# A change to a kernel

A Trainium2 kernel in raw Bass. Each change is traced through the code before it is run; then its result is given, and at the end why.

## The inputs

From the reference program:

~~~python
D_MODEL = 1024
BATCH = 1
SEQ = 256
DEPTH = 1
PLE_DIM = 256
D_FF = 2816
MLA_HEADS = 8
MLA_NOPE = 64
MLA_ROPE = 32
MLA_QK = MLA_NOPE + MLA_ROPE
MLA_V = 64
MLA_Q_RANK = 256
MLA_KV_RANK = 128
ROPE_THETA = 10000.0
DIFF_HEADS = 4
DIFF_QK = 64
DIFF_V = 2 * DIFF_QK
MIX_WIDTH = MLA_HEADS * MLA_V + DIFF_HEADS * DIFF_V
IN_SIZES = (MLA_Q_RANK, MLA_KV_RANK, MLA_ROPE,
            DIFF_HEADS * 2 * DIFF_QK, DIFF_HEADS * 2 * DIFF_QK, DIFF_HEADS * DIFF_V)
N_IN = sum(IN_SIZES)
IN_OFFSETS = [int(v) for v in np.cumsum(IN_SIZES)[:-1]]
Q_BLOCK = 128
EPS = 1e-6
DEPTH_2 = 2
N_EVEN = (DEPTH_2 + 1) // 2
N_ODD = DEPTH_2 // 2
HG_HEADS = 4
HG_DK = 128
HG_DV = 128
HG_WIDTH = HG_HEADS * HG_DK
HG_CHUNK = 32
CV_CH = D_MODEL - HG_HEADS * HG_DV
CV_K = 31
IN_COLS = 4 * HG_WIDTH + 2 * CV_CH
POOL_WINDOWS = (2, 4, 8, 16)
POOL_GROUPS = len(POOL_WINDOWS)
POOL_CH = D_MODEL // POOL_GROUPS
MEM_LEN = 256
XA_HEADS = 4
XA_DH = D_MODEL // XA_HEADS
LN_EPS = 1e-5
RMS_EPS = 1e-6
def setup_inputs(seed=0):
    out = dict(first_inputs(seed))
    for name, value in second_inputs(seed + 1).items():
        if name != "x":
            out[name + "_2"] = value
    return out
def setup_inputs(seed=0):
    import zlib
    import numpy as np
    out = dict(_drawn_inputs(seed))
    spreads = {}
    factors = {'g_ffn1': 5.415,
     'g_mix': 3.133,
     'g_q_lat': 8.0,
     'g_kv_lat': 8.0,
     'g_mla_q': 8.0,
     'g_mla_k': 8.0,
     'g_diff_q': 6.005,
     'g_diff_k': 6.309,
     'g_diff_sub': 5.774,
     'g_ffn2': 7.943,
     'g_ple_in': 8.0,
     'b_ple_gate': 8.0,
     'g_ple_out': 6.263,
     'lb_param_2': 6.795,
     'mem_ln_g_2': 8.0,
     'mem_ln_b_2': 5.492,
     'hg_norm_g_2': 8.0,
     'cv_b_2': 64.0,
     'cv_ln_g_2': 64.0,
     'cv_ln_b_2': 64.0,
     'pool_scale_2': 8.0}
    for name, (base, spread) in spreads.items():
        noise = np.random.default_rng([zlib.crc32(name.encode()), seed]).standard_normal(out[name].shape)
        drawn = base * np.exp(spread * noise) if base else spread * noise
        out[name] = __import__('jax').numpy.asarray(drawn.astype(out[name].dtype))
    for name, factor in factors.items():
        out[name] = (out[name] * factor).astype(out[name].dtype)
    return out
~~~

## The kernel

This version passes the check below. Parts that the changes do not touch are left out, as marked.

~~~python
import math
from contextlib import ExitStack
import numpy as np
import concourse.bass as bass
from concourse import mybir
F32 = mybir.dt.float32
F32R = mybir.dt.float32r
I32 = mybir.dt.int32
ALU = mybir.AluOpType
ACT = mybir.ActivationFunctionType
AX_X = mybir.AxisListType.X
P = 128
S = 256
D = 1024
# ... lines 15 to 18 left out
MLA_HEADS, NOPE, ROPE, MLA_V = 8, 64, 32, 64
DIFF_HEADS, DIFF_QK, DIFF_V = 4, 64, 128
HG_HEADS, HG_CHUNK = 4, 32
NCHUNK = S // HG_CHUNK
# ... lines 23 to 25 left out
BAND = P + max(POOL_WINDOWS)
# ... lines 27 to 30 left out
SCALE_MLA = (NOPE + ROPE) ** -0.5
# ... lines 32 to 36 left out
BLK = TILES * P
# ... lines 38 to 40 left out
AHEAD = 2
LATER = RAW - 4
WARM = 10
HALF = D // 2
# ... lines 45 to 47 left out
def ffn_place(kind, n, i=0):
    if n == 0 and kind != "D":
        return i + (4 if kind == "U" else 0)
    if kind == "D":
        return 8 + 12 * n + 4 + i if n < 4 else 60 + i
    if n < 5:
        return 8 + 12 * (n - 1) + (8 if kind == "U" else 0) + i
    return 56 + i
FFN_END = ((4, 0, 0), (4, 1, 0), (5, 0, 0), (4, 0, 1), (4, 1, 1), (5, 0, 1))
LAT = Q_RANK + KV_RANK + ROPE
LAT_PARTS = ((0, Q_RANK), (Q_RANK, KV_RANK), (Q_RANK + KV_RANK, ROPE))
IN_ORDER = (("lat", 0), ("lat", 1), ("dq", 0), ("dq", 1), ("lat", 2), ("lat", 3), ("dq", 2), ("dq", 3),
            ("dk", 0), ("dk", 1), ("dk", 2), ("dk", 3))
QK = NOPE + ROPE
OUT_K = ((0, 1), (2, 4), (5, 6), (7, 3))
XA_OUT = ((0, 0), (0, 1), (1, 0), (0, 2), (0, 3), (1, 1), (1, 2), (1, 3))
AB_OUT = ((0, 0), (0, 1), (1, 0), (1, 1), (0, 2), (0, 3), (1, 2), (1, 3))
LAYOUT = [("ffn1", FFN_BLOCKS), ("w_in", 12), ("kvup", 1), ("w_dv", 4), ("mem0a", 2), ("qup", 2), ("mem0c", 14),
          ("w_out", 8), ("ffn2", 4), ("ple_proj", 2), ("ffn2b", FFN_BLOCKS - 4), ("mem1a", 2), ("ple_gate", 8), ("ab_in", 20), ("ab_g", 4), ("mem1b", 4), ("ab_out", 8), ("mem1c", 2), ("xa_q0", 8), ("xa_o0", 8),
          ("ffn3", FFN_BLOCKS - AHEAD), ("mem1d", 2), ("pool", 2), ("mem1e", 6),
          ("xa_q1", 8), ("xa_o1", 8), ("ffn4", FFN_BLOCKS - AHEAD)]
FIRST = {}
COUNT = dict(LAYOUT)
NB = 0
# ... lines 72 to 78 stand in the diff
FIRST_CUT = (0, FIRST_W + HALF, FIRST_W + BLK + 2 * S, FIRST_W + BLK + 6 * S)
def first_x(c):
    return 8 + c * S + (0 if c < 2 else BLK)
def loads_of(b):
    return 16 * (b // RAW + (1 if b % RAW else 0))
def split_of(b):
    return parts_of(b) + 1
def slot(b):
    return (parts_of(b) - 1) % RING
def slot_before(b):
    c = b - 1
    while c >= 0 and (c in WHOLE or parts_of(c) != parts_of(b) - RING):
        c -= 1
    return c
PRM = {}
NPRM = 0
for _name, _cols in [("g_ffn1", 8), ("g_mix", 8), ("g_q_lat", 2), ("g_kv_lat", 1), ("g_mla_q", 1), ("g_mla_k", 1),
                     ("g_diff_q", 1), ("g_diff_k", 1), ("lambda", 4), ("g_diff_sub", 1), ("g_ffn2", 8), ("g_ple_in", 8),
                     ("b_ple", 8), ("g_ple_out", 8), ("lb", 12), ("mem_g", 8), ("mem_b", 8), ("hg_g", 4), ("cv_b", 4),
                     ("cv_g", 4), ("cv_lnb", 4), ("rope_q", 2 * ROPE), ("rope_k", 2 * ROPE), ("ln_g", 48), ("ln_b", 48), ("cv_w", CC * CV_K)]:
    PRM[_name] = NPRM
# ... lines 100 to 106 stand in the diff
    c = np.zeros((P, NCST), np.float32)
    def put(name, a):
        c[:a.shape[0], CST[name]:CST[name] + a.shape[1]] = a
    p = np.arange(P)
# ... lines 111 to 117 stand in the diff
    ang = np.concatenate([ang, ang], 1).reshape(2, P, ROPE).transpose(1, 0, 2)
    sign = np.where(np.arange(ROPE) < ROPE // 2, -1.0, 1.0)
    put("rope", np.concatenate([np.cos(ang), np.sin(ang) * sign], 1).reshape(P, 4 * ROPE))
    dist = np.abs(p[:, None, None] + P * np.arange(2)[None, :, None] - np.arange(S)[None, None, :])
    put("dist", dist.reshape(P, 2 * S))
    s = np.zeros((32, 4, P))
    for h in range(4):
        s[2 * h, h, :64] = 1.0
        s[2 * h + 1, h, 64:] = 1.0
    put("spread", s.reshape(32, 4 * P))
    return c
def pool_bands():
    t, parts = np.arange(P)[:, None], []
    for w in POOL_WINDOWS:
        for first, n in ((0, BAND), (P, P)):
            s = np.arange(n)[None, :]
            inside = (t <= s) & (t > s - w)
            parts.append(inside / np.minimum(first + s + 1, w) - (t == s))
    return np.concatenate(parts, 1).astype(np.float32)
def build(nc, x_d, first_d, mem_d, pT, prm_d, id_d, cst_d, late_d, row_d, w_d, out):
    with ExitStack() as ctx:
        def sb(name, shape, dt=F32):
            return ctx.enter_context(nc.sbuf_tensor(name, shape, dt))
        def sem(name):
            return ctx.enter_context(nc.semaphore(name))
        PB = [ctx.enter_context(nc.psum_tensor(f"bank{i}", [P, 512], F32)) for i in range(8)]
# ... lines 144 to 165 left out
        small = sb("small", [P, 88])
        ARENA = 10368
        arena = sb("arena", [P, ARENA])
        mem_tok = kv_mem[:, 2, :].rearrange("p (t n) -> p t n", n=D)
        mem_n = kv_mem[:, 3, :].rearrange("p (t n) -> p t n", n=D)
        mem_f = kv_mem[:, 2, :].rearrange("p (c s) -> p c s", s=S)
        k_mem = [kv_mem[:, 2 * l, :].rearrange("p (c s) -> p c s", s=S) for l in range(2)]
        v_mem = [kv_mem[:, 2 * l + 1, :].rearrange("p (t n) -> p t n", n=D) for l in range(2)]
        sq_sum = [tokst[:, 4 * v:4 * v + 4] for v in range(4)]
        rs_tok = [tokst[:, 16 + 2 * v:18 + 2 * v] for v in range(4)]
        rs_var = tokst[:, 24:26]
        ln_bn = [tokst[:, 32 + 12 * t:44 + 12 * t] for t in range(2)]
        ln_mv = [tokst[:, 56 + 2 * t:58 + 2 * t] for t in range(2)]
        ln_var, ln_r, ln_m = (tokst[:, a:a + 2] for a in (60, 62, 64))
        ln_var_of = tokst[:, 56:60].rearrange("p (t k) -> p t k", k=2)[:, :, 1:2]
        minus_half = tokst[:, 68:76]
        neg_max = [small[:, 4 * k:4 * k + 4] for k in range(2)]
        row_sum = [small[:, 8 + 4 * k:12 + 4 * k] for k in range(2)]
        lam_e, lam_p, neg_lam = small[:, 16:18], small[:, 18:20], small[:, 20:21]
        g_q_scaled, g_sub_scaled = small[:, 21:22], small[:, 22:23]
        hg_over, pool_over = scaled[:, 0:4], scaled[:, 4:12]
        lb_e, lb_t, lower, upper = small[:, 28:40], small[:, 40:44], small[:, 44:48], small[:, 48:52]
        decay = small[:, 56:88]
        def col(name, k=0, n=1, rows=P):
# ... lines 190 to 196 stand in the diff
            return const(name, 30 - 2 * h, P, rows)
        def spread(h, n=P):
            return const("spread", h * P, n)
        def region(at, *shape):
            n = 1
            for k in shape:
                n *= k
            v = arena[:, at:at + n]
            assert at + n <= ARENA
            if len(shape) == 2:
                v = v.rearrange("p (a b) -> p a b", b=shape[1])
            if len(shape) == 3:
                v = v.rearrange("p (a b c) -> p a b c", b=shape[1], c=shape[2])
            return v, at + n
        q_mla, at = region(0, 8, S)
        k_mla, at = region(at, 8, S)
        v_mla, at = region(at, 2, 512)
        dq, at = region(at, 4, S)
        dk, at = region(at, 4, S)
        dv, at = region(at, 2, 512)
        lat_n, s4 = region(at, 2, LAT)
        sq_b, _ = region(s4, 2, 512)
        lat_sqs, _ = region(s4, 2, LAT)
        sq_q, _ = region(ARENA - 8 * 2 * QK, 2, 2, 4 * QK)
        d_out, _ = region(at, 4, S)
# ... lines 222 to 224 left out
        head_bias = [xs[:, 4:6, 1, :], xs[:, 6:8, 1, :], rlat[:, :].rearrange("p (t n) -> p t n", n=S), region(36 * S, 2, S)[0]]
        def diff_tok(k, t):
            return xs[:, 4 * k + 2 * t:4 * k + 2 * t + 2, 1, :]
        rope_cos = [rlat[:, 128 * k:128 * k + 64].rearrange("p (t n) -> p t n", n=ROPE) for k in range(2)]
        rope_sin = [rlat[:, 128 * k + 64:128 * k + 128].rearrange("p (t n) -> p t n", n=ROPE) for k in range(2)]
        lat_ss, lat_r, rms_e = rstd[:, 0:6], rstd[:, 8:14], rstd[:, 16:18]
        dq_ss, dq_r, dk_ss, dk_r, k_ss, k_r = (rstd[:, 32 + 16 * k:48 + 16 * k] for k in range(6))
        q_ss, q_r = rstd[:, 128:160], rstd[:, 160:208]
        mix_e = kv_mem[:, 2, :].rearrange("p (a b c) -> p a b c", b=2, c=S)
        mix_pt = kv_mem[:, 3, 0:4 * S].rearrange("p (a b c) -> p a b c", b=2, c=S)
        xa_e, at = region(8 * S, 4, 2, S)
        xa_pt, at = region(at, 2, 2, S)
        ahead_raw, _ = region(at, AHEAD, BLK)
        ahead_hi = [flat(h_hi[:, 4 * k:4 * k + 4, :]) for k in range(AHEAD)]
        ahead_lo = [flat(h_lo[:, 4 * k:4 * k + 4, :]) for k in range(AHEAD)]
        sg, _ = region(0, 2, 512)
        hf, _ = region(2 * 512, 2, 512)
        diag, at = region(4 * 512, 2, P)
        p_raw, at = region(at, 2, S)
        pp, at = region(at, 8, S)
        pp_sq, at = region(at, 8, S)
        gate, at = region(at, 8, S)
        UB = S + CV_K - 1
        NG = HG_HEADS * NCHUNK
        ub, at = region(0, CC, UB)
        conv, at = region(at, CC, S)
        ag, at = region(at, CC, S)
# ... lines 252 to 258 stand in the diff
        ho_sq_buf, _ = region(s1, 2, HALF)
        s2 = at
        hk, at = region(at, HG_HEADS, S)
        hq, at = region(at, HG_HEADS, S)
        hv, at = region(at, 2, 512)
        s3 = at
        kt, at = region(at, HG_HEADS, S)
        kend_t, _ = region(s3, 2, 512)
        hg, at = region(at, 2, HALF)
        ho_rc, ho_ss = rstd[:, 0:2 * HG_HEADS], rstd[:, 2 * HG_HEADS:4 * HG_HEADS]
        ho = flat(ag).rearrange("p (t n) -> p t n", n=HALF)
        state = [xs[:, 4 * k:4 * k + 4, 1, :].rearrange("p c (n v) -> p c n v", v=P) for k in range(2)]
        def state_of(h, n):
            return state[h % 2][:, n // 2, n % 2, :]
        xq = q_mla
        first, _ = region(18 * S, FIRST_CUT[-1])
        first_w = first[:, FIRST_W:FIRST_W + BLK]
        late, _ = region(28 * S, 4 * (BAND + P) + D)
        pool_gain = late[:, 4 * (BAND + P):]
        ln_rows = region(8 * S, 2, D)[0]
        y_mid, y_rows = (kv_mem[:, k, :].rearrange("p (t n) -> p t n", n=D) for k in range(2))
        def band(g, t):
            at = g * (BAND + P) + t * BAND
            return late[:, at:at + (P if t else BAND)]
# ... lines 283 to 308 left out
        e_ready, hk_ready = sems("e_ready hk_ready")
        sc_ps, sc_ready, kend_ps, kend_tr, ds_ps, st_ready, ho_ps, ho_sq, rooted, hy_t = sems(
            "sc_ps sc_ready kend_ps kend_tr ds_ps st_ready ho_ps ho_sq rooted hy_t")
# ... lines 312 to 322 left out
        FFN3, FFN4 = FIRST["ffn3"] - AHEAD, FIRST["ffn4"] - AHEAD
        AHEAD_AT = {FIRST["xa_q0"] + 4: (0, FIRST["mem1c"]), FIRST["xa_q1"] + 4: (1, FIRST["mem1e"])}
# ... lines 325 to 329 left out
        X_PART = [k for k, (a, b) in enumerate(XH_PART) for _ in range(a, b)]
# ... lines 331 to 334 left out
        Y_LAST = {v: [FIRST[name] + at for at in ats] for v, name, ats in (
            (1, "ffn1", (62, 65)), (2, "w_out", (3, 7)), (3, "ffn2b", (58, 61)))}
        MIX_READ = {c: FIRST["w_out"] + 5 + i for i, pair in enumerate(OUT_K) for c in pair}
        FREE = {1: FIRST["ffn1"] + 60, "mix": FIRST["mem0a"], 3: FIRST["ffn2b"] + 56, 4: FIRST["ab_in"],
                "hy": FIRST["mem1b"], "xo0": FIRST["xa_o0"], "xo1": FIRST["xa_o1"]}
# ... lines 340 to 342 left out
        Z_DONE = {v: (b0 + h0, b0 + last) for v, b0, h0, last in (
            (5, FIRST["ab_out"], 5, 7), (6, FIRST["xa_o0"], 4, 7), (7, FFN3, 62, 65), (9, FIRST["xa_o1"], 4, 7), (10, FFN4, 62, 65))}
# ... lines 345 to 357 left out
        Y_PARTS = ((0, slice(0, HALF)), (0, slice(HALF, D)), (1, slice(0, HALF)), (1, slice(HALF, D - S)), (1, slice(D - S, D)))
# ... lines 359 to 362 left out
        def half(bank, k):
            return PB[bank][:, (k % 2) * S:(k % 2) * S + S]
        def bc(ap, n):
            return ap.rearrange("p (o s) -> p o s", o=1).broadcast_to([ap.shape[0], n, ap.shape[1]])
# ... lines 367 to 386 left out
        def gain_of(b):
            h = b - FIRST["pool"]
# ... lines 389 to 398 left out
        def _(sp):
            for k in range(4):
                if k < 3:
                    cut = slice(*FIRST_CUT[k:k + 2])
# ... lines 403 to 405 left out
            for b in range(4, NB):
# ... lines 407 to 423 left out
                if b - LATER in (FIRST["ffn3"] + 6, FIRST["ffn4"] + 6):
                    l = 0 if b < FIRST["ffn4"] else 1
                    sp.wait_ge(t_ps, NH + XA_HEADS * (l + 1))
                    sp.dma_start(ln_rows, row_d[l]).then_inc(row_in, 16)
                if b - LATER == FIRST["ffn4"] + 24:
                    sp.wait_ge(xt_ready, XT[5] + 4)
                    sp.dma_start(ln_rows, row_d[2]).then_inc(row_in, 16)
                if b - LATER == FIRST["ffn3"] + 8:
                    sp.wait_ge(block_done, FIRST["xa_q0"])
                    sp.dma_start(late, late_d).then_inc(late_in, 16)
                if b - RAW in WHOLE:
# ... lines 435 to 443 left out
        def _(pool):
# ... lines 445 to 456 left out
            def distances(h):
                nc.gpsimd.tensor_scalar(head_bias[h], const("dist", 0, 2 * S).rearrange("p (t n) -> p t n", n=S),
# ... lines 459 to 471 left out
            nc.gpsimd.memset(flat(go_on).rearrange("p (g s) -> p g s", s=HG_CHUNK)[:, :, 0:1], 0.0).then_inc(ones_set, 1)
            pool.wait_ge(hk_ready, 2)
            nc.gpsimd.memset(sc[:, :, :], 0.0).then_inc(hk_ready, 1)
            root("ho", ho_rc, rv[:, 0:2 * HG_HEADS])
# ... lines 476 to 480 left out
            for b in range(FIRST["pool"], FIRST["pool"] + 2):
# ... lines 482 to 489 left out
        def _(act):
            nb = [0]
            def part_hi(b):
# ... lines 493 to 495 left out
                if FIRST["pool"] <= b < FIRST["pool"] + 2:
                    act.wait_ge(pool_w, b - FIRST["pool"] + 1)
                nc.scalar.activation(w_hi[:, slot(b), :], w_raw[:, b % RAW, :], ACT.Copy).then_inc(hi_ready, 1)
            def behind(b):
                if b + RING < NB and b + RING not in WHOLE:
# ... lines 501 to 523 left out
            def embedding(k):
                done(FIRST["ple_proj"] + k // 2)
                w = slice(2 * k, 2 * k + 2)
                nc.scalar.activation(flat(pp[:, w, :]), PB[PP_BANK[k]][:, :], ACT.Copy).then_inc(pp_evac, 1)
                nc.scalar.activation(flat(pp_sq[:, w, :]), PB[PP_BANK[k]][:, :], ACT.Square).then_inc(pp_sqr, 1)
            def memory_norm():
                act.wait_ge(mem_stat, 2)
                for t in range(2):
                    for h in range(2):
                        w = slice(h * HALF, (h + 1) * HALF)
# ... lines 534 to 540 left out
            def memory_hi():
                for k in range(4):
                    w = slice(2 * k, 2 * k + 2)
# ... lines 544 to 551 left out
            def token_ffn(f, b0):
# ... lines 553 to 585 left out
                if f == 1:
                    behind(FIRST["ple_proj"])
                    embedding(0)
                    embedding(1)
                    behind(FIRST["ple_proj"] + 1)
# ... lines 591 to 632 left out
            def ln_x(v, t, lo=0, hi=DC):
                s = slice(t * P, (t + 1) * P)
# ... lines 635 to 646 left out
            def ln_x_all(v, lo, hi):
                for k in range(lo, hi):
# ... lines 649 to 651 left out
                    w = slice(2 * k, 2 * k + 2)
# ... lines 653 to 683 left out
            def head_out(n, head):
# ... lines 685 to 690 left out
                elif kind == "mla":
                    if h == 0:
                        act.wait_ge(block_done, FREE["mix"])
                    r = slice(MLA_V * (h % 2), MLA_V * (h % 2) + MLA_V)
# ... lines 695 to 731 left out
            for k in range(2):
                act.wait_ge(first_in[k], 16)
                w = slice(k * HALF, (k + 1) * HALF)
# ... lines 735 to 747 left out
            token_ffn(0, FIRST["ffn1"])
# ... lines 749 to 752 left out
            for _ in range(4):
# ... lines 754 to 791 left out
            for _ in range(3):
# ... lines 793 to 845 left out
            token_ffn(1, FIRST["ffn2"])
# ... lines 847 to 859 left out
            ends = flat(bsum).rearrange("p (g s) -> p g s", s=HG_CHUNK)[:, :, HG_CHUNK - 1:HG_CHUNK]
            for n in range(20):
                b = FIRST["ab_in"] + n
# ... lines 863 to 865 left out
                if n == 12:
                    act.wait_ge(f_ready, HG_HEADS)
                    nc.scalar.activation(logf[:, :, :], logf[:, :, :], ACT.Ln).then_inc(logf_ready, 1)
                blk()
                if 8 <= n < 12:
                    h = n - 8
                    done(b)
                    nc.scalar.activation(kt[:, h, :], half(4 + n % 4, 0), ACT.Sigmoid).then_inc(f_sig, 1)
# ... lines 874 to 876 left out
                    nc.scalar.activation(logf[:, h, :], kt[:, h, :], ACT.Identity, scale=upper[:, h:h + 1],
                                         bias=lower[:, h:h + 1]).then_inc(f_ready, 1)
                    nc.scalar.activation(hk[:, h, :], hk[:, h, :], ACT.Copy, scale=upper[:, h:h + 1]).then_inc(k_ready, 1)
                if 12 <= n < 16:
                    done(b)
                    nc.scalar.activation(hq[:, n - 12, :], half(4 + n % 4, 0), ACT.Copy).then_inc(q_evac, 1)
                if n == 19:
                    done(b)
                    for t in range(2):
                        nc.scalar.activation(hv[:, t, :], PB[4 + t][:, :], ACT.Copy).then_inc(v_copy, 1)
                if n == 14:
                    act.wait_ge(b_ready, 1)
                    nc.scalar.activation(eb[:, :, :], bsum[:, :, :], ACT.Exp).then_inc(e_ready, 1)
                    nc.scalar.activation(kt[:, :, :], bsum[:, :, :], ACT.Exp, scale=-1.0).then_inc(e_ready, 1)
# ... lines 891 to 896 left out
            for h in range(HG_HEADS):
                if h == HG_HEADS - 2:
                    done(FIRST["ab_g"] + 3)
                    for t in range(2):
                        nc.scalar.activation(hg[:, t, :], PB[6 + t][:, :], ACT.Silu).then_inc(g_silu, 1)
                if h == HG_HEADS - 1:
# ... lines 903 to 906 left out
                for t in range(2):
                    w, k = slice(h * P, (h + 1) * P), 2 * h + t
                    nc.scalar.activation(ho_sq_buf[:, t, w], PB[4 + t][:, w], ACT.Square, accum_out=ho_ss[:, k:k + 1]).then_inc(ho_sq, 1)
                if 0 < h < HG_HEADS - 1:
# ... lines 911 to 917 left out
            for h in range(HG_HEADS):
# ... lines 919 to 975 left out
        def _(dve):
# ... lines 977 to 991 left out
            def behind(b):
                if b + RING < NB and b + RING not in WHOLE:
# ... lines 994 to 1007 left out
            def rsqrt_guess(y, v):
                t = rt[0:y.shape[0], 0:y.shape[1]]
                link(nc.vector.tensor_scalar(t.bitcast(I32), v.bitcast(I32), 1, None, ALU.logical_shift_right))
                link(nc.vector.tensor_scalar(y.bitcast(I32), t.bitcast(I32), -1.0, MAGIC, ALU.mult, ALU.add))
# ... lines 1012 to 1078 left out
            def memory_lo():
                for k in range(4):
                    w = slice(2 * k, 2 * k + 2)
                    dve.wait_ge(mem_hi, k + 1)
                    low(m_lo[:, w, :], mem_f[:, w, :], m_hi[:, w, :], mem_lo)
            def rope_tables():
                dve.wait_ge(cst_in, 16)
                for k, name in enumerate(("rope_q", "rope_k")):
                    for part, table in enumerate((rope_cos[k], rope_sin[k])):
                        mark(nc.vector.tensor_tensor(table, const("rope", 2 * ROPE * part, 2 * ROPE).rearrange("p (t n) -> p t n", n=ROPE),
                                                     bc(col(name, ROPE * part, ROPE), 2), ALU.mult))
# ... lines 1090 to 1108 left out
            def parameters():
# ... lines 1110 to 1116 left out
                nc.vector.tensor_tensor(lb_e.rearrange("p (r c) -> p r c", c=4), col("lb", 0, 12).rearrange("p (r c) -> p r c", c=4),
                                        bc(lb_t, 3), ALU.subtract).then_inc(lam_prod, 1)
# ... lines 1119 to 1122 left out
            def token_ffn(f, b0):
# ... lines 1124 to 1153 left out
                if f == 1:
                    behind(FIRST["ple_proj"])
                    behind(FIRST["ple_proj"] + 1)
# ... lines 1157 to 1221 left out
            def last_rows(t):
                for h in range(2):
                    w = slice(h * HALF, (h + 1) * HALF)
# ... lines 1225 to 1233 left out
            def residual_rows(f):
# ... lines 1235 to 1238 left out
                for x, (g, _) in parts:
                    mark(nc.vector.tensor_tensor(x, x, g, ALU.mult))
                settle()
                for x, (_, b) in parts:
# ... lines 1243 to 1267 left out
            def ln_lo(v, t, lo=0, hi=NX):
                s = slice(t * P, (t + 1) * P)
                for k in range(lo, hi):
                    c = slice(*XH_PART[k])
                    dve.wait_ge(xh_ready, XH[v] + NX * t + k + 1)
                    low(x_lo[:, c, s], xs[:, c, 0, s], x_hi[:, c, s], xl_ready)
            def ln_lo_all(v, lo, hi):
                for k in range(lo, hi):
                    c = slice(2 * k, 2 * k + 2)
# ... lines 1277 to 1317 left out
            def head_lo(n, head):
                kind, h, l = head
                o = PB[4 + n % 2]
                if kind == "mla":
                    r = slice(MLA_V * (h % 2), MLA_V * (h % 2) + MLA_V)
# ... lines 1323 to 1368 left out
            for k in range(2):
                w = slice(k * HALF, (k + 1) * HALF)
# ... lines 1371 to 1379 left out
            token_ffn(0, FIRST["ffn1"])
# ... lines 1381 to 1386 left out
            for _ in range(6):
                blk()
            dve.wait_ge(proj_sq, 6)
            for k, (_, n) in enumerate(LAT_PARTS):
# ... lines 1391 to 1428 left out
            R2 = ROPE // 2
            dve.wait_ge(lat_norm, 6)
            kr = lat_n[:, :, Q_RANK + KV_RANK:LAT]
            k_cos, k_sin = (rv[:, 64 * k:64 * k + 64].rearrange("p (t n) -> p t n", n=ROPE) for k in range(2))
            mark(nc.vector.tensor_tensor(k_cos, kr, rope_cos[1], ALU.mult))
            mark(nc.vector.tensor_tensor(k_sin[:, :, 0:R2], kr[:, :, R2:ROPE], rope_sin[1][:, :, 0:R2], ALU.mult))
            mark(nc.vector.tensor_tensor(k_sin[:, :, R2:ROPE], kr[:, :, 0:R2], rope_sin[1][:, :, R2:ROPE], ALU.mult))
# ... lines 1436 to 1450 left out
            for a, n, lo, hi in ((0, NOPE, 0, 2), (16, ROPE, 2, 3)):
# ... lines 1452 to 1456 left out
            for t in range(2):
                for g in range(2):
                    k = 2 * t + g
                    mark(nc.vector.tensor_tensor(qf[:, t, 4 * g:4 * g + 4, :].rearrange("p h (a n) -> p (h a) n", n=ROPE),
                                                 PB[k][:, 0:4 * QK].rearrange("p (g n) -> p g n", n=ROPE),
                                                 q_r[:, 12 * k:12 * k + 12].rearrange("p (g o) -> p g o", o=1).broadcast_to([P, 12, ROPE]),
# ... lines 1463 to 1465 left out
            q_sin = rv[:, :].rearrange("p (t h n) -> p t h n", t=2, n=ROPE)
            qr = qf[:, :, :, NOPE:QK]
            mark(nc.vector.tensor_tensor(q_sin[:, :, :, 0:R2], qr[:, :, :, R2:ROPE], of_heads(rope_sin[0][:, :, 0:R2]), ALU.mult))
            mark(nc.vector.tensor_tensor(q_sin[:, :, :, R2:ROPE], qr[:, :, :, 0:R2], of_heads(rope_sin[0][:, :, R2:ROPE]), ALU.mult))
# ... lines 1470 to 1519 left out
            token_ffn(1, FIRST["ffn2"])
# ... lines 1521 to 1541 left out
                    dve.wait_ge(xh_ready, FILL[4] + c + 1)
                    low(x_lo[:, c, :], xs[:, c, 0, :], x_hi[:, c, :], xl_ready)
            embed(DC - 1)
            embedded_lo(0, DC)
            taps, made, comes = [0] * CC, [0] * CC, (0, 6, 12, 26)
            last = [None]
            def conv_taps(n):
                for _ in range(min(n, CC * CV_K - sum(taps))):
                    c = [c for c in range(CC) if taps[c] < CV_K and sum(taps) >= comes[c]]
                    c = min(c, key=lambda i: (i == last[0], taps[i]))
                    k, last[0] = taps[c], c
                    src, w = ub[:, c, k:k + S], col("cv_w", c * CV_K + k)
                    if k == 0:
                        dve.wait_ge(u_ready, c + 1)
                        ins = nc.vector.tensor_scalar(conv[:, c, :], src, w, col("cv_b", c), ALU.mult, ALU.add)
                    else:
                        dve.wait_ge(vec_chain, made[c])
                        ins = nc.vector.scalar_tensor_tensor(conv[:, c, :], src, w, conv[:, c, :], ALU.mult, ALU.add)
                    if k < CV_K - 1:
                        mark(ins)
                        made[c] = chain[0]
                    else:
                        ins.then_inc(conv_done, 1)
                    taps[c] += 1
# ... lines 1566 to 1574 stand in the diff
            for n in range(20):
                if n < 8 and n % 2:
                    dve.wait_ge(ag_sig, n // 2 + 1)
                    nc.vector.tensor_tensor(ub[:, n // 2, CV_K - 1:], half(3 + n % 4, 0), ag[:, n // 2, :], ALU.mult
                                            ).then_inc(u_ready, 1)
                conv_taps(ahead[n])
                if n == 12:
                    dve.wait_ge(logf_ready, 1)
                    nc.vector.tensor_tensor_scan(flat(bsum), flat(go_on), flat(logf), 0.0, ALU.mult, ALU.add).then_inc(b_ready, 1)
                if n == 15:
                    dve.wait_ge(e_ready, 2)
                    dve.wait_ge(k_ready, HG_HEADS)
                    nc.vector.tensor_tensor(kt[:, :, :], kt[:, :, :], hk[:, :, :], ALU.mult).then_inc(hk_ready, 1)
                if n == 16:
                    dve.wait_ge(q_evac, HG_HEADS)
                    nc.vector.tensor_tensor(hq[:, :, :], hq[:, :, :], eb[:, :, :], ALU.mult).then_inc(hk_ready, 1)
                if n == 17:
                    dve.wait_ge(hk_ready, 1)
                    dve.wait_ge(e_ready, 3)
                    nc.vector.tensor_tensor(flat(hk).rearrange("p (g s) -> p g s", s=HG_CHUNK),
                                            flat(kt).rearrange("p (g s) -> p g s", s=HG_CHUNK),
                                            decay.rearrange("p (g o) -> p g o", o=1).broadcast_to([P, NG, HG_CHUNK]), ALU.mult
                                            ).then_inc(hk_ready, 1)
                if n == 0:
# ... lines 1599 to 1604 left out
            for h in range(HG_HEADS):
# ... lines 1606 to 1608 left out
                dve.wait_ge(ds_ps, (NCHUNK - 1) * (h + 1))
                mark(nc.vector.tensor_copy(state_of(h, 1), PB[0][:, 0:P]))
                for n in range(1, NCHUNK - 1):
                    settle()
                    ins = nc.vector.scalar_tensor_tensor(state_of(h, n + 1), state_of(h, n),
                                                         decay[:, h * NCHUNK + n:h * NCHUNK + n + 1],
                                                         PB[n % 4][:, n // 4 * P:n // 4 * P + P], ALU.mult, ALU.add)
                    if n < NCHUNK - 2:
# ... lines 1617 to 1622 left out
            dve.wait_ge(ho_sq, 2 * HG_HEADS)
            nc.vector.tensor_scalar(rv[:, 0:2 * HG_HEADS], ho_ss, 1.0 / P, RMS_EPS, ALU.mult, ALU.add).then_inc(var_ready, 1)
# ... lines 1625 to 1627 left out
            for h in (0, 2, 1, 3):
                for t in range(2):
                    w, k = slice(h * P, (h + 1) * P), 2 * h + t
# ... lines 1631 to 1635 left out
            for h in range(HG_HEADS):
# ... lines 1637 to 1663 left out
            while nb[0] < FIRST["ab_out"] + 5:
# ... lines 1665 to 1698 left out
        def _(pe):
# ... lines 1700 to 1705 left out
            def three(out, wh, wl, xh, xl, start=False, stop=False):
                nc.tensor.matmul(out, wh, xh, start=start, stop=False, skip_group_check=True)
                nc.tensor.matmul(out, wh, xl, start=False, stop=False, skip_group_check=True)
                return nc.tensor.matmul(out, wl, xh, start=False, stop=stop, skip_group_check=True)
            def tile(b, n, w=P):
                s = slice(n * P, n * P + w)
# ... lines 1712 to 1725 left out
            def whole_pair(b, outs, x, ready):
                for w, lo, hi in ((0, 0, TILES - 1), (1, 0, TILES - 1), (0, TILES - 1, TILES), (1, TILES - 1, TILES)):
# ... lines 1728 to 1730 left out
                    for k in range(lo, hi):
                        ready(k)
                        ins = nc.tensor.matmul(outs[w], w_raw[:, (b + w) % RAW, k * P:(k + 1) * P], x[:, k, 0, :], start=k == 0,
                                               stop=k == TILES - 1, skip_group_check=True)
# ... lines 1735 to 1745 left out
            def beside(b, bank, k):
                wh, wl = tile(b, k)
                nc.tensor.matmul(bank[:, :], wh, flat(x_hl[:, k, :, :]), start=k == 0, stop=k == TILES - 1, skip_group_check=True)
                return nc.tensor.matmul(bank[:, 0:S], wl, x_hl[:, k, 0, :], start=False, stop=k == TILES - 1, skip_group_check=True)
# ... lines 1750 to 1789 left out
            def residual(banks, h, tokens=(0, 1)):
                for t in tokens:
                    for c in range(4 * h, 4 * h + 4):
                        nc.tensor.matmul(PB[banks[t]][:, c % 4 * P:c % 4 * P + P], xs[:, c, 0, t * P:(t + 1) * P], ident,
                                         start=False, stop=False, is_transpose=True, skip_group_check=True)
            def token_turns(blocks, outs, chunks, hi, lo, start, stop, first=None, ready=None, between=None, ahead=0, turned=None, second=None):
                for t in range(2):
                    s = slice(t * P, (t + 1) * P)
                    if t and second:
                        second()
                    for i, b in enumerate(blocks):
                        if t == 0 and i >= ahead:
                            arrived(b)
                        for k, c in enumerate(chunks[i]):
                            if ready:
                                ready(c, t)
                            o = slice(k * HALF, (k + 1) * HALF)
# ... lines 1807 to 1817 left out
            def turn_x(v, h):
                pe.wait_ge(xt_ready, XT[v] + 2 * h + 2)
                for k in range(2):
                    for c in (4 * h + k, 4 * h + k + 2):
                        for t in range(2):
                            s = slice(t * P, (t + 1) * P)
                            ins = nc.tensor.transpose(turned_x(v, c)[:, s], xs[:, c, 0, s], ident)
                    ins.then_inc(xt_ps, 1)
            def token_rows(b, outs, chunks, w, hi, lo, start, stop=False, ready=None):
                arrived(b)
                for k, c in enumerate(chunks):
                    if ready:
                        ready(c)
                    for t in range(2):
                        s, o = slice(t * P, (t + 1) * P), slice(k * w, (k + 1) * w)
# ... lines 1833 to 1835 left out
            def token_last(b, outs, chunks, hi, lo, first):
                arrived(b)
                for t in range(2):
                    s = slice(t * P, (t + 1) * P)
                    for k, c in enumerate(chunks):
                        o = slice(k * HALF, (k + 1) * HALF)
# ... lines 1842 to 1852 left out
            def embedding():
                pe.wait_ge(pin_lo, 2)
                for g in range(2):
                    b = FIRST["ple_proj"] + g
# ... lines 1857 to 1862 left out
            def token_ffn(f, b0):
# ... lines 1864 to 1876 left out
                def first_gate(b):
                    def products(kind, k):
                        c, o = 2 * b + k, slice(k * HALF, (k + 1) * HALF)
# ... lines 1880 to 1885 left out
                        for t in range(2):
                            ins = nc.tensor.matmul(PB[t][:, :], xa[:, c, t * P:(t + 1) * P], wa[:, b, o], start=c == 0 and kind == "high",
                                                   stop=c == 7 and kind == "low w", skip_group_check=True)
# ... lines 1889 to 1973 left out
            def mem_blocks(l, lo, hi):
                for m in range(lo, hi):
# ... lines 1976 to 1990 left out
                    for k in range(2):
                        for t in range(2):
                            if n and not l and i == k == 0 and t:
                                pe.wait_ge(mem_evac, 2)
                            c, q, w = 2 * i + k, slice(t * P, (t + 1) * P), slice(k * HALF, (k + 1) * HALF)
# ... lines 1996 to 1998 left out
            def scores(n, head):
                kind, h, l = head
                if kind == "diff":
                    if n:
                        pe.wait_ge(s_biased, 4 * n)
                    for m in range(2):
                        r = slice(DIFF_QK * m, DIFF_QK * m + DIFF_QK)
# ... lines 2006 to 2031 left out
            def weighted(n, head):
# ... lines 2033 to 2040 left out
                elif kind == "mla":
# ... lines 2042 to 2045 left out
                    pair = slice(h // 2 * P, h // 2 * P + P)
                    for k in range(2):
                        ins = nc.tensor.matmul(o[:, 0:S], v_mla[:, k, pair], pt_buf(n)[:, k, :], start=k == 0, stop=k == 1)
                else:
                    if h >= 2:
                        pe.wait_ge(xo_lo, XA_HEADS * l + h - 1)
                    for c in range(2):
                        for k in range(2):
                            at = h * S + c * P
                            ins = nc.tensor.matmul(o[:, c * S:(c + 1) * S], v_mem[l][:, k, at:at + P], pt_buf(n)[:, k, :],
                                                   start=c == 0 and k == 0, stop=k == 1, skip_group_check=True)
# ... lines 2057 to 2059 left out
            def token_out(v, order, ahead, ready, after, turned=None):
# ... lines 2061 to 2071 left out
                last = [blk() for _ in order[ahead:]]
                token_turns(last, [PB[k] for k in Z_BANK[v][1]], [(2 * j, 2 * j + 1) for _, j in order[ahead:]], x_hi, x_lo, False, True,
                            first=y_ready, turned=turned, second=lambda: residual(Z_BANK[v][1], 1, (1,)))
            def memory_attention(l):
                n0 = NH + XA_HEADS * l
                steps = {3: "s0", 4: "s1", 5: "t0", 6: "s2 t1 v0", 7: "t2 v1 s3"}
# ... lines 2078 to 2107 left out
            def warm(out, n):
                for _ in range(n):
# ... lines 2110 to 2112 left out
            token_ffn(0, FIRST["ffn1"])
# ... lines 2114 to 2131 left out
            for part, first, signal in ((512, 2, v_up), (0, 4, block_done)):
                pe.wait_ge(lat_lo, 3 if part == 0 else 1)
                for t in range(2):
                    s = slice(t * P, (t + 1) * P)
# ... lines 2136 to 2163 left out
            for k in range(2):
                b = blk()
                arrived(b)
                for t in range(2):
                    s = slice(t * P, (t + 1) * P)
                    for g in range(2):
                        o = slice(4 * QK * g, 4 * QK * (g + 1))
# ... lines 2171 to 2186 left out
            for i in range(NH + 2):
# ... lines 2188 to 2200 left out
                if i == 7:
                    pe.wait_ge(mem_evac, 9)
                    for h in range(DIFF_HEADS):
                        pe.wait_ge(do_sq, h + 1)
                        ins = row_sums(PB[6][:, 0:S], "rows_all", h, xs[:, h, 1, :], h == 0, h == DIFF_HEADS - 1)
                    ins.then_inc(do_stat, 1)
                if i == 12:
                    pe.wait_ge(do_rows, 1)
                    for h in range(DIFF_HEADS):
                        ins = nc.tensor.matmul(half(1 - h // 2, h), spread(h), rows[:, 0:S], start=True, stop=True)
# ... lines 2211 to 2235 left out
            token_ffn(1, FIRST["ffn2"])
# ... lines 2237 to 2251 left out
                    nc.tensor.matmul(half(5, 1), ones, flat(diag), start=True, stop=True).then_inc(rb_ps, 1)
                elif c > 1:
                    chunk(b, half(GATE_BANK[c], 0), x_hi, x_lo)
            for n in range(20):
                b = blk()
                if n in (2, 3):
                    pe.wait_ge(mem_evac, 11 + n)
                if 4 <= n < 12 and n % 2 == 0:
                    pe.wait_ge(u_ready, n // 2 - 1)
                elif 4 <= n < 12:
                    pe.wait_ge(ag_sig, n // 2 - 1)
                elif 12 <= n < 16:
                    pe.wait_ge(f_sig, 2 * (n - 11))
                elif n == 16:
                    pe.wait_ge(q_evac, 2)
                if n == 1:
                    whole_pair(b - 1, (half(4, 0), half(5, 0)), xs, lambda k: pe.wait_ge(res_ready, k + 1))
                elif n == 0:
                    continue
                elif n >= 16:
                    token_rows(b, PB[4:6], (2 * n - 32, 2 * n - 31), HALF, x_hi, x_lo, n == 16, n == 19)
                elif b in WHOLE:
                    whole_chunk(b, half(4 + n % 4, 0), xs, lambda k: pe.wait_ge(res_ready, k + 1))
                else:
# ... lines 2276 to 2284 stand in the diff
                for h in range(HG_HEADS):
                    ins = nc.tensor.transpose(PB[2 + t][:, h * P:(h + 1) * P], hk[:, h, t * P:(t + 1) * P], ident)
                ins.then_inc(kend_ps, 1)
            def output_gate(i):
                b = blk()
                if b not in WHOLE:
                    token_rows(b, PB[6:8], (2 * i, 2 * i + 1), HALF, x_hi, x_lo, i == 0, i == 3)
                    return
                pe.wait_ge(raw_in[b % RAW], loads_of(b))
                for k in range(2):
                    for t in range(2):
                        ins = nc.tensor.matmul(PB[6 + t][:, :], xs[:, 2 * i + k, 0, t * P:(t + 1) * P],
                                               w_raw[:, b % RAW, k * HALF:(k + 1) * HALF], start=i == 0 and k == 0, stop=i == 3 and k == 1,
                                               skip_group_check=True)
                ins.then_inc(block_done, 1)
            pe.wait_ge(v_copy, 2)
# ... lines 2301 to 2310 stand in the diff
                if h < HG_HEADS - 1:
                    output_gate(h + 1)
                else:
                    pe.wait_ge(g_silu, 1)
                    mem_blocks(1, 2, 3)
                pe.wait_ge(st_ready, h + 1)
# ... lines 2317 to 2324 stand in the diff
                                           skip_group_check=True)
                ins.then_inc(ho_ps, 1)
            pe.wait_ge(g_silu, 2)
            mem_blocks(1, 3, 5)
            for k, h in enumerate((0, 2, 1, 3)):
                pe.wait_ge(hy_f, 2 * k + 2)
                for t in range(2):
                    ins = nc.tensor.transpose(half(1 - h % 2, h // 2)[:, t * P:(t + 1) * P], ho[:, t, h * P:(h + 1) * P], ident)
                if k % 2:
                    ins.then_inc(hy_t, 1)
            mem_blocks(1, 5, 6)
            def turn_conv(i):
                if i == 0:
                    for c in range(CC):
                        pe.wait_ge(conv_done, c + 1)
                        for t in range(2):
                            ins = nc.tensor.transpose(PB[4 + t][:, c * P:(c + 1) * P], conv[:, c, t * P:(t + 1) * P], ident)
                    ins.then_inc(conv_ps, 1)
                if i == 2:
                    pe.wait_ge(conv_na, 1)
                    pe.wait_ge(conv_nd, 1)
                    for c in range(CC):
                        for t in range(2):
                            ins = nc.tensor.transpose(half(4 + c // 2, c)[:, t * P:(t + 1) * P], xs[:, c, 1, t * P:(t + 1) * P], ident)
# ... lines 2349 to 2360 left out
            for h in range(2):
                for k in range(2):
                    for c in (4 * h + k, 4 * h + k + 2):
                        nc.tensor.matmul(pooled(c)[:, 0:BAND], xs[:, c, 1, 0:P], band(c // 2, 0), start=True, stop=False,
                                         skip_group_check=True)
                        ins = nc.tensor.matmul(pooled(c)[:, P:S], xs[:, c, 1, P:S], band(c // 2, 1), start=False, stop=True,
                                               skip_group_check=True)
# ... lines 2368 to 2374 left out
            for t in range(2):
                s = slice(t * P, (t + 1) * P)
                if t:
                    pe.wait_ge(xn_ready, XN[7] + 4)
                for g in range(4):
# ... lines 2380 to 2382 left out
                    for k in range(2):
                        o = slice((g % 2 * 2 + k) * S, (g % 2 * 2 + k + 1) * S)
# ... lines 2385 to 2389 left out
            for t in range(2):
                s = slice(t * P, (t + 1) * P)
                for c in range(DC):
                    ins = nc.tensor.matmul(PB[Z_BANK[8][c // 4][t]][:, c % 4 * P:c % 4 * P + P], xs[:, c, 0, s], ident,
                                           start=False, stop=c % 4 == 3, is_transpose=True, skip_group_check=True)
# ... lines 2395 to 2424 left out
def rope_swapped(a):
    h = ROPE // 2
    return np.concatenate([a[..., h:], a[..., :h]], -1)
def weight_stream(x):
# ... lines 2429 to 2436 left out
    at = np.cumsum([0, Q_RANK, KV_RANK, ROPE, 512, 512, 512])
# ... lines 2438 to 2460 left out
    parts["ab_in"] = np.concatenate([gated, columns(np.concatenate([f, q], 1)), token_blocks(v, HALF, 2)[0]])
# ... lines 2462 to 2469 left out
    return np.concatenate([parts[name] for name, count in LAYOUT] + ahead)
def small_parameters(x):
    prm = np.zeros((P, NPRM), np.float32)
    def put(name, a, k=0):
        a = a.reshape(-1, P).T if a.size >= P else a.reshape(-1, 1)
        prm[:a.shape[0], PRM[name] + k:PRM[name] + k + a.shape[1]] = a
    for name, key in (("g_ffn1", "g_ffn1"), ("g_mix", "g_mix"), ("g_q_lat", "g_q_lat"), ("g_kv_lat", "g_kv_lat"),
# ... lines 2477 to 2480 left out
        put(name, x[key])
    for name, key in (("g_mla_q", "g_mla_q"), ("g_mla_k", "g_mla_k")):
        g = x[key][0]
        put(name, np.concatenate([g[:NOPE], np.ones(ROPE, np.float32)]))
        at = PRM["rope_" + name[-1]]
        prm[:, at:at + 2 * ROPE] = np.concatenate([g[NOPE:], rope_swapped(g[NOPE:])])
    for name in ("g_diff_q", "g_diff_k"):
        put(name, np.tile(x[name][0], 2))
    for k, name in enumerate(("lambda_q1", "lambda_k1", "lambda_q2", "lambda_k2")):
        put("lambda", x[name][0], k)
    for l in range(2):
        for k, name in enumerate(("mix", "xa", "ffn")):
            put("ln_g", x[f"ln_{name}_g_2"][l], 16 * k + 8 * l)
            put("ln_b", x[f"ln_{name}_b_2"][l], 16 * k + 8 * l)
# ... lines 2495 to 2500 left out
def kernel(**inputs):
# ... lines 2502 to 2505 left out
    arrays = {"x": tokens_first(x["x"]), "first": np.concatenate([gain, xf[:, :2 * S], stream[0], xf[:, 2 * S:]], 1), "mem": np.ascontiguousarray(x["mem_2"].reshape(2, P, D).transpose(1, 0, 2)), "pT": features_first(x["p"], 2),
              "prm": small_parameters(x), "ident": np.eye(P, dtype=np.float32), "cst": constants(),
              "late": np.concatenate([pool_bands(), np.broadcast_to(x["pool_scale_2"].reshape(1, D), (P, D))], 1),
              "ln_rows": np.stack([np.broadcast_to(np.stack([x[f"ln_{name}_{k}_2"][l] for k in "gb"]), (P, 2, D))
# ... lines 2510 to 2517 left out
~~~

## The check

Each version is built for the chip and then run in the instruction-level simulator with its race detector on. The run must end, and the outputs must be finite and agree with the reference within bounds. A version can fail by a data race, a semaphore race, a deadlock, NaN or inf, wrong values, a read of memory that it has not written, or a refusal by the build. The simulator fills memory that was never written with NaN and refuses most reads of bytes that still belong to an earlier tile.

## Change 1, to the kernel above

~~~diff
--- before.py
+++ after.py
@@ -72,7 +72,7 @@
 for _name, _count in LAYOUT:
     FIRST[_name] = NB
     NB += _count
-WHOLE = [FIRST["ab_in"] + n for n in (0, 1, *range(10, 16), 20)]
+WHOLE = [FIRST["ab_in"] + n for n in (0, 1, *range(10, 16))]
 def parts_of(b):
     return b + 1 - sum(w <= b for w in WHOLE)
 FIRST_W = 8 + 2 * S
@@ -100,7 +100,7 @@
     NPRM += _cols
 CST = {}
 NCST = 0
-for _name, _cols in [("rows_all", 158), ("causal", P), ("rope", 4 * ROPE), ("dist", 2 * S), ("spread", 4 * P)]:
+for _name, _cols in [("rows_all", 158), ("causal", HG_CHUNK), ("rope", 4 * ROPE), ("dist", 2 * S), ("spread", 4 * P)]:
     CST[_name] = NCST
     NCST += _cols
 def constants():
@@ -111,7 +111,7 @@
     w = np.zeros((P, 158))
     w[:, 31] = w[:, 30] = 1.0
     put("rows_all", w)
-    put("causal", (p[:, None] // HG_CHUNK == p[None, :] // HG_CHUNK) & (p[:, None] <= p[None, :]))
+    put("causal", p[:, None] % HG_CHUNK <= np.arange(HG_CHUNK)[None, :])
     pos = np.arange(S, dtype=np.float32)
     inv = np.float32(10000.0) ** (-np.arange(0, ROPE, 2, dtype=np.float32) / np.float32(ROPE))
     ang = pos[:, None] * inv[None, :].astype(np.float32)
@@ -190,7 +190,7 @@
             return prm[0:rows, PRM[name] + k:PRM[name] + k + n]
         def const(name, a, n, rows=P):
             return cst[0:rows, CST[name] + a:CST[name] + a + n]
-        causal = const("causal", 0, P)
+        causal = const("causal", 0, HG_CHUNK)
         def flat(ap):
             return ap.rearrange("p a b -> p (a b)")
         def rows_of(name, h, rows=P):
@@ -252,7 +252,7 @@
         s0 = at
         logf, at = region(at, HG_HEADS, S)
         eb, _ = region(s0, HG_HEADS, S)
-        sc, _ = region(s0, 2, 512)
+        sc, _ = region(s0, 2 * HG_HEADS, HG_CHUNK)
         s1 = at
         bsum, at = region(at, HG_HEADS, S)
         go_on = kv_mem[:, 3, 0:4 * S].rearrange("p (a b) -> p a b", b=S)
@@ -1566,9 +1566,8 @@
             def masked_scores():
                 dve.wait_ge(sc_ps, 1)
                 dve.wait_ge(hk_ready, 4)
-                for t in range(2):
-                    nc.vector.copy_predicated(sc[:, t, :].rearrange("p (h q) -> p h q", q=P), bc(causal.bitcast(I32), HG_HEADS),
-                                              PB[t][:, :].rearrange("p (h q) -> p h q", q=P)).then_inc(sc_ready, 1)
+                nc.vector.copy_predicated(sc[:, :, :], bc(causal.bitcast(I32), 2 * HG_HEADS),
+                                          half(1, 1).rearrange("p (h q) -> p h q", q=HG_CHUNK)).then_inc(sc_ready, 1)
             dve.wait_ge(ones_set, 5)
             ahead = (0, 0, 2, 1, 3, 0, 0, 0, 0, 0, 0, 27, 8, 0, 1, 11, 0, 0, 4, 4)
             behind_lo = (0, 0, 3, 0, 3, 0, 14, 0, 0, 0, 0, 0, 0, 0, 0, 0, 0, 0, 0, 3)
@@ -2276,9 +2275,12 @@
                     chunk(b, half(4 + n % 4, 0), x_hi, x_lo, operand(4))
             pe.wait_ge(hk_ready, 2)
             for t in range(2):
-                s = slice(t * P, (t + 1) * P)
                 for h in range(HG_HEADS):
-                    ins = nc.tensor.matmul(PB[t][:, h * P:(h + 1) * P], kt[:, h, s], hq[:, h, s], start=True, stop=True)
+                    for j in range(4):
+                        r, q = slice(j * HG_CHUNK, (j + 1) * HG_CHUNK), t * HG_HEADS + h
+                        s = slice(t * P + j * HG_CHUNK, t * P + (j + 1) * HG_CHUNK)
+                        ins = nc.tensor.matmul(half(1, 1)[r, q * HG_CHUNK:(q + 1) * HG_CHUNK], kt[:, h, s], hq[:, h, s],
+                                               start=True, stop=True, skip_group_check=True)
             ins.then_inc(sc_ps, 1)
             pe.wait_ge(hk_ready, 4)
             for t in range(2):
@@ -2301,10 +2303,11 @@
             output_gate(0)
             for h in range(HG_HEADS):
                 pe.wait_ge(kend_tr, 2)
-                pe.wait_ge(sc_ready, 2)
                 if h:
                     pe.wait_ge(st_ready, h)
                 for n in range(NCHUNK - 1):
+                    if n == 1:
+                        pe.wait_ge(sc_ready, 1)
                     r, t = slice(n % 4 * HG_CHUNK, (n % 4 + 1) * HG_CHUNK), n // 4
                     nc.tensor.matmul(PB[n % 4][:, t * P:(t + 1) * P], kend_t[r, t, h * P:(h + 1) * P],
                                      hv[r, t, h * P:(h + 1) * P], start=True, stop=True).then_inc(ds_ps, 1)
@@ -2317,8 +2320,10 @@
                 if h:
                     pe.wait_ge(ho_sq, 2 * h)
                 w = slice(h * P, (h + 1) * P)
-                for t in range(2):
-                    nc.tensor.matmul(PB[4 + t][:, w], sc[:, t, w], hv[:, t, w], start=True, stop=False, skip_group_check=True)
+                for n in range(NCHUNK):
+                    r, t = slice(n % 4 * HG_CHUNK, (n % 4 + 1) * HG_CHUNK), n // 4
+                    nc.tensor.matmul(PB[4 + t][r, w], sc[r, t * HG_HEADS + h, :], hv[r, t, w], start=True, stop=n == 0,
+                                     tile_position=(n % 4 * HG_CHUNK, n % 4 * HG_CHUNK), skip_group_check=True)
                 for n in range(1, NCHUNK):
                     r, s = slice(n % 4 * HG_CHUNK, (n % 4 + 1) * HG_CHUNK), slice(n * HG_CHUNK, (n + 1) * HG_CHUNK)
                     ins = nc.tensor.matmul(PB[4 + n // 4][r, w], hq[:, h, s], state_of(h, n), start=False, stop=True,
~~~

### Trace

1. Hunks in order.
 - `WHOLE` drops `FIRST["ab_in"] + 20`, which is `ab_g` block 0. This moves `parts_of`, `slot` and `split_of` by one from there on.
 - Constant `causal` goes from 128 to 32 columns, so `NCST` shrinks by 96.
 - The mask becomes `p % 32 <= arange(32)`.
 - The view `causal` follows.
 - `sc` goes from (2, 512) to (8, 32), 256 columns at `s0`.
 - `masked_scores` becomes one `copy_predicated` from `half(1, 1)`, with one `sc_ready` increment.
 - Scores become 32 matmuls of M=32, N=32 into bank 1, columns 256 to 511.
 - The `sc_ready` wait becomes 1 and moves to `n == 1`.
 - The product with `hv` becomes 8 matmuls of K=32, M=32 with a `tile_position`, into banks 4 and 5.

2. Block 20 of `ab_in`. `output_gate(0)` tests `if b not in WHOLE` and now takes `token_rows(b, PB[6:8], (0, 1), HALF, x_hi, x_lo, True, False)`. Blocks 1 to 3 of the gate already take that branch, so `x_hi` and `x_lo` are live there. Banks 6 and 7 stay the target, and `start` is true only for `i == 0`. The body of `token_rows` is partly left out; block n=16 uses it with `start` true in the same way.

3. Who splits block 20 into high and low? ACT and DVE run `behind(b)` under `b + RING < NB and b + RING not in WHOLE`, so the removal itself enables the split. `part_hi` uses `slot(b)`, and `slot_before` skips entries in `WHOLE` and matches `parts_of(c) == parts_of(b) - RING`. `slot`, `slot_before` and `split_of` all derive from `WHOLE`. The stretch 10 to 15 consumes no slots, so the slot's earlier occupant is older than block 10.

4. Can this extra split block the queues? It needs raw block 20, whose buffer last held 20 - RAW. If that is one of 10 to 15, PE must finish it. PE at n = 12 to 15 waits `f_sig` 2, 4, 6, 8, raised during ACT's n = 8 to 11. PE first needs ACT's `q_evac` at n = 16. PE can therefore reach block 15 while ACT stands at n = 12. If 20 - RAW is 16 or above, that block's raw buffer is released by its split rather than by PE. Block 21 already had the same shape, one block later. No cycle appears in the printed lines; the value of RING is left out.

5. Mask values. The old mask was block-diagonal by 32 with key <= query. Partition p is key p % 32 of its chunk, and column c is query c of the same chunk; p % 32 <= c is the same triangle. `put` receives (128, 32) and `NCST` follows `_cols`. `bc(causal.bitcast(I32), 8)` gives [128, 8, 32]. The float 1.0 has nonzero bits, so the predicate holds as before.

6. Score layout by hand. For t=0, h=0, j=0: r is 0:32, q=0, s is 0:32, output `PB[1][0:32, 256:288]`. For t=0, h=3, j=2: r is 64:96, q=3, s is 64:96, columns 352:384. For t=1, h=3, j=3: r is 96:128, q=7, s is 224:256, columns 480:512. `lhsT` is `kt`, so the output partition is the key. K is 128 and M is 32 at an output start of 0, 32, 64 or 96. The kept matmul `PB[4 + n // 4][r, w], hq[:, h, s]` has the same K=128, M=32 form without a `tile_position`. All 8 x 4 cells are written, so the 128 x 256 read meets no unwritten word.

7. Do the 32 `start=True` flags harm one another? Each clears bits in bank 1 for its own quadrant, not data, and no later matmul accumulates there. The finished scores survive. `.then_inc(sc_ps, 1)` sits on the last matmul, and the Trainium skill's TensorE page states that matmuls complete in program order, so `sc_ps >= 1` covers all 32.

8. `sc` bytes. Pool runs `memset(sc[:, :, :], 0.0)` after `hk_ready >= 2`, which follows the DVE read of `eb` in the same bytes. The memset and the decay product raise the count to 4, and `masked_scores` waits `hk_ready` 4. Unpredicated cells therefore hold zero. The new region [s0, s0 + 256) lies inside the former one. The `copy_predicated` has a single PSUM data input and a 4-byte SBUF output; the operands all start at partition 0.

9. Moved wait. For h=0, n=0 PE writes `PB[0][:, 0:128]` before `sc_ready`. The scores no longer occupy bank 0, and DVE is at most reading bank 1. Earlier users of bank 0 had to be finished before the old score write, which stood earlier in PE's stream behind the same `hk_ready` 2 wait. At n=1, `pe.wait_ge(sc_ready, 1)` precedes the write to `PB[1][:, 0:128]`, so bank 1 is not written while DVE reads it. n=2 and n=3 use banks 2 and 3 behind `kend_tr` 2. n=5 returns to bank 1 after the wait, and n=6 is the last trip.

10. Could the wait of 1 hang or race? `sc_ready` now receives one increment in total, and the printed waits ask for 1. `masked_scores` waits on `sc_ps` and `hk_ready` only, both raised without anything at or after PE's n=1. Its call site is left out; the old code needed it before any `ds_ps`, a stronger demand. Whether a left-out line waits `sc_ready` 2 cannot be seen.

11. `kend_t` shares `s3` with `kt`. It is written after `kend_ps`, raised by transposes placed after the score matmuls, so the new reads of `kt` have finished by then.

12. New product. For n=0: r is 0:32, t=0, `sc[0:32, h, :]` against `hv[0:32, 0, w]` into `PB[4][0:32, w]`, tile (0, 0). For n=5: r is 32:64, t=1, `sc[32:64, 4 + h, :]` into `PB[5][32:64, w]`, tile (32, 32). For n=7: r is 96:128, index 4 + h, tile (96, 96). The index matches q = t * 4 + h of step 6. Positions match the operand and output start partitions, which the skill's TensorE page requires. The output row is the query, and the sum runs over its chunk's keys: the same value as with the block-diagonal mask.

13. Accumulation bits. Each of n=0..7 owns one bank x quadrant. `start=True` for n=1 clears quadrant 1 of bank 4 and leaves quadrant 0 alone. Afterwards the state matmuls for n=1..7 use `start=False` in (bank n // 4, quadrant n % 4), where the bits of columns w are set, so they add. Chunk 0 gets no state term, as `stop=n == 0` reflects. For h=1 the starts clear head 0's bits, but head 0's sums are complete, and `ho_sq` 2h has guarded ACT's read.

14. Row tiles 0, 32, 64 and 96 write bank 4 back to back with nothing between. Is this a bank conflict? The skill's PSUM page quotes AWS that different row tiles may not access one bank at once, while its measurement of error 1004 is for one bank x quadrant. Here each row tile has its own quadrant; n=4 goes to bank 5. The following state matmuls use all rows, and the first touches quadrant 1, written earlier by tile (32, 32), so it is not a pair of row tiles of one tiling mode. A detector working by whole bank might object; one working by quadrant or by bytes finds only separate cells. The `ds` products notably give each row tile its own bank, so this remains the weakest place.

15. Weighing. Values, masks, indices and waits close. The riskiest new access is the set of diagonal tiles in banks 4 and 5, closed by the output slice `[r, w]` with one quadrant per row tile. The remaining doubts are a whole-bank rule for row tiles, which would show as B, and left-out waits. The forecast is a pass.

Verdict before the run: it passes the check (chance of passing: 75 in 100).

### Result

The version passed the check.

## Why change 1 passed

A near version failed with a data race:

~~~text
PsumBankConflict: PSUM bank conflict (core 0): PE WRITE(bank1) and the earlier DVE READ(bank1) both use PSUM bank 1, partitions 0-31, and nothing orders them: the earlier instruction is DVE instruction #695 and engine PE is only synchronized with DVE instructions through #680.
Prior Instruction I-4408 : DVE CopyPredicated wait:S[hk_ready]>=4 out=[dt.float32@arena_set+3192:[[10368, 128], [1, 256]]] in=[dt.int32@cst_set+158:[[1342, 128], [0, 8], [1, 32]], dt.float32@bank1_set+256:[[512, 128], [1, 256]]]  update:S[sc_ready]++1
[cut]
~~~

From that version to this one:

~~~diff
--- before.py
+++ after.py
@@ -2307,4 +2307,6 @@
                     pe.wait_ge(st_ready, h)
                 for n in range(NCHUNK - 1):
+                    if n == 1:
+                        pe.wait_ge(sc_ready, 1)
                     r, t = slice(n % 4 * HG_CHUNK, (n % 4 + 1) * HG_CHUNK), n // 4
                     nc.tensor.matmul(PB[n % 4][:, t * P:(t + 1) * P], kend_t[r, t, h * P:(h + 1) * P],
@@ -2319,5 +2321,4 @@
                     pe.wait_ge(ho_sq, 2 * h)
                 w = slice(h * P, (h + 1) * P)
-                pe.wait_ge(sc_ready, 1)
                 for n in range(NCHUNK):
                     r, t = slice(n % 4 * HG_CHUNK, (n % 4 + 1) * HG_CHUNK), n // 4
~~~

The riskiest place is bank 1. The scores of all four heads now sit in `half(1, 1)`, columns 256 to 511, and DVE's `copy_predicated` reads them there. The state products of the same stretch write `PB[n % 4]`, so trip n = 1 writes `PB[1][:, 0:128]` and n = 5 writes columns 128 to 255. The columns are disjoint from the scores, yet the bank and the quadrants are shared. The PSUM skill page makes bank x quadrant the unit that must be ordered, not the address, and the message applies the same rule: "both use PSUM bank 1, partitions 0-31".

The line that keeps order is `pe.wait_ge(sc_ready, 1)` under `if n == 1:`. It stands ahead of both bank 1 writes, and the single `sc_ready` increment is attached to that DVE read. Trip n = 0 may run early because it writes bank 0, where no scores lie any more.

The near version had this wait only after the loop, before the `hv` products. Its message names the read `bank1_set+256` with `S[sc_ready]++1` and says PE was synchronized with DVE only through #680, while the read is #695. The PE instruction is cut from the message; it is likely the n = 1 product of head 0.

The trace in hindsight. The forecast was right. Step 9 decided it, by placing `pe.wait_ge(sc_ready, 1)` before the first bank 1 write. No number in the trace recounts as false. Step 3 is a guess where it says the slot's "earlier occupant is older than block 10": blocks 16 to 19 take four slots, so this needs `RING` above 4, and `RING` is not printed. Step 4 rests on unprinted `RAW` and `RING`, step 10 on an unseen call site, step 11 on the unseen write of `kend_t`. The pass settles for the simulator the whole-bank doubt of step 14 and the `sc_ready` doubt of step 10. On a chip the row tiles in banks 4 and 5 are not run: AWS's wording forbids a shared bank, while the measured error was for a shared bank x quadrant.

To carry over. When a change packs results that another engine reads into the unused columns of a PSUM bank, find the later accesses to that bank and quadrant by engines other than the reader, reads included and in any column, and check that each is ordered behind that read, as here by the wait on the reader's semaphore.
